# A change to a kernel

A Trainium2 kernel in raw Bass. Each change is traced through the code before it is run; then its result is given, and at the end why.

## The inputs

From the reference program:

~~~python
D_MODEL = 1024
BATCH = 1
SEQ = 256
DEPTH = 4
N_MIXERS = 3
N_GDN = (DEPTH + 2) // 3
N_SB = (DEPTH + 1) // 3
N_DSA = DEPTH // 3
D_FF = 2816
NORM_EPS = 1e-6
ROPE_THETA = 500000.0
Q_BLOCK = 128
GDN_HEADS = 8
GDN_HEAD_DIM = 128
GDN_DIM = GDN_HEADS * GDN_HEAD_DIM
GDN_CONV = 4
GDN_CHUNK = 64
GDN_IN = 4 * GDN_DIM + 2 * GDN_HEADS
SB_HEADS = 8
SB_HEAD_DIM = 128
SB_DIM = SB_HEADS * SB_HEAD_DIM
DSA_HEADS = 8
DSA_Q_RANK = 384
DSA_KV_RANK = 256
DSA_ROPE_DIM = 32
DSA_NOPE_DIM = 96
DSA_QK_DIM = DSA_ROPE_DIM + DSA_NOPE_DIM
DSA_V_DIM = 128
DSA_IDX_HEADS = 8
DSA_IDX_DIM = 64
DSA_TOPK_MAX = 256
DSA_IN = DSA_Q_RANK + DSA_KV_RANK + DSA_ROPE_DIM + DSA_IDX_DIM + DSA_IDX_HEADS
DEPTH_2 = 2
GRID_W = 64
CTX_LEN = 256
HEAD_DIM = 64
NA_HEADS = D_MODEL // 2 // HEAD_DIM
NA_WIN_ROWS = 8
NA_WIN_COLS = 16
DIFF_HEAD_DIM = 64
DIFF_V_DIM = 2 * DIFF_HEAD_DIM
DIFF_HEADS = D_MODEL // 2 // DIFF_V_DIM
NA_WIDTH = NA_HEADS * HEAD_DIM
DIFF_V_WIDTH = DIFF_HEADS * DIFF_V_DIM
def setup_inputs(seed=0):
    out = dict(first_inputs(seed))
    for name, value in second_inputs(seed + 1).items():
        if name != "x":
            out[name + "_2"] = value
    return out
def setup_inputs(seed=0):
    import zlib
    import numpy as np
    out = dict(_drawn_inputs(seed))
    spreads = {}
    factors = {'dsa_ckv_norm': 7.393, 'na_rpb_2': 5.021}
    for name, (base, spread) in spreads.items():
        noise = np.random.default_rng([zlib.crc32(name.encode()), seed]).standard_normal(out[name].shape)
        drawn = base * np.exp(spread * noise) if base else spread * noise
        out[name] = jnp.asarray(drawn.astype(out[name].dtype))
    for name, factor in factors.items():
        out[name] = (out[name] * factor).astype(out[name].dtype)
    return out
~~~

## The kernel

This version passes the check below. Parts that the changes do not touch are left out, as marked.

~~~python
from contextlib import ExitStack
import numpy as np
import concourse.bass as bass
from concourse import mybir
F32, F32R = mybir.dt.float32, mybir.dt.float32r
ALU, ACT, AX = mybir.AluOpType, mybir.ActivationFunctionType, mybir.AxisListType
P = 128
T = 256
D = 1024
KC = D // P
F = 2816
STEPS = F // 256
SLOTS = 3
PW = KC * 256
# ... lines 15 to 41 left out
MOD_OPS = ["ffn2_0", "ffn1_1", "ffn2_1", "ffn1_2", "ffn2_2", "ffn1_3"]
MOD_PIECES = 2 * 9 * KC // 2
MOD_EACH = MOD_PIECES // len(MOD_OPS)
CTX_CHUNKS = 5 * KC
MOD_JOBS = [(m, w) for m in range(MOD_PIECES) for w in range(2 if 2 * m < CTX_CHUNKS else 1)]
def mod_jobs(name):
    f = MOD_OPS.index(name)
    return [g for g, (m, _) in enumerate(MOD_JOBS) if m // MOD_EACH == f]
# ... lines 50 to 60 left out
def piece_banks(kind):
    if kind == "ffn":
        return {f"gu{s}1": 3 * s if s else 1 for s in range(STEPS)}
    return PIECES_OF[kind]() if kind in PIECES_OF else {}
GDN_ORDER = [0, 1, 4, 5, 8, 9, 2, 3, 6, 7, 10, 11, 12, 13, 14, 15]
def gdn_uses():
    u = ["gates", "cols"]
    for half in range(2):
        u += [f"D{half}{p}" for p in range(2)] + [f"ss{half}{p}" for p in range(4)]
# ... lines 70 to 124 left out
def column_table():
    widths = []
    for i in range(4):
        widths += [(f"ffn1_norm{i}", KC), (f"mix_norm{i}", KC), (f"ffn2_norm{i}", KC)]
    widths += [("final_norm", KC), ("final_g", KC), ("c", 2 * KC)]
    for l in range(2):
        widths += [(f"mod_b{l}", 9 * KC)] + [(f"norm_g{l}{s}", KC) for s in range(3)]
# ... lines 132 to 134 left out
    widths += [("diff_subln_g", 1), ("diff_lambda", 256), ("conv_w", 3 * KC)]
# ... lines 136 to 148 left out
def bank_uses(kind, prm):
    if kind == "ffn":
        return ["row0", "row1"] * ("l" in prm) + [f"{n}" for s in range(STEPS) for n in (f"gu{s}0", f"gu{s}1", f"t{s}")]
# ... lines 152 to 158 left out
PIECES = dict(ffn=3 * STEPS, final=0, mod=0, rows=0, gdn=21, sb=16, dsa=13, attn=24, conv=16)
# ... lines 160 to 169 left out
class Chain:
    def __init__(self, eng, sem):
        self.eng, self.sem, self.n, self.at = eng, sem, 0, lambda c: c
    def mark(self, ins):
        ins.then_inc(self.sem, 1)
        self.n += 1
    def wait(self):
        self.eng.wait_ge(self.sem, self.at(self.n))
    def link(self, ins):
        self.mark(ins)
        self.wait()
def build(nc, wts, vec_d, const_d, x_d, c_d, bias_d, mods_d, rows_d, out, ops):
    starts, use, total = schedule(ops)
    with ExitStack() as ctx:
        def sb(name, shape, dt=F32):
            return ctx.enter_context(nc.sbuf_tensor(name, shape, dt))
        def sem(name):
            return ctx.enter_context(nc.semaphore(name))
# ... lines 188 to 190 left out
        x = sb("x", [P, 2, D])
        c = sb("c", [P, 2, D])
        h = sb("h", [P, KC, T])
        h_hi = sb("h_hi", [P, KC, T], F32R)
        h_lo = sb("h_lo", [P, KC, T], F32R)
        hid_hi = sb("hid_hi", [P, 2, 2, T], F32R)
        hid_lo = sb("hid_lo", [P, 2, 2, T], F32R)
        row = sb("row", [P, D])
# ... lines 199 to 201 left out
        der = sb("der", [P, 2, 2, 9 * KC])
        rstd = sb("rstd", [P, NB])
        arena = sb("arena", [P, ARENA])
        wrk = ctx.enter_context(nc.psum_tensor("wrk", [P, BANKS, NB], F32))
        acc = ctx.enter_context(nc.psum_tensor("acc", [P, BANKS, NB], F32))
        silu_cc = sb("silu_cc", [P, KC, 2])
# ... lines 208 to 227 left out
        gated_out = area(14336, NB)
        last_row = area(4096, D)
        g_q, g_k, g_z, g_v = area(0, KC, T), area(2048, KC, T), area(4096, KC, T), c[:].rearrange("p t d -> p (t d)").rearrange("p (a b) -> p a b", b=T)
        g_lt, g_u, g_vi, g_xs = (area(6144 + 1024 * q, 8, P) for q in range(4))
        g_u0, g_s = g_xs[:, 0:4, :], g_xs[:, 4:8, :]
        g_lts = area(10240, 2, 8, P)
        g_eg = g_lts[:, 1, 0:4, :]
        g_ed = g_u.rearrange("p a b -> p (a b)").rearrange("p (a b) -> p a b", b=T)
        g_rq, g_rk = (v.rearrange("p a b -> p (a b)").rearrange("p (a b) -> p a b", b=T) for v in (g_vi, g_xs))
        g_qk, g_bv, g_kd = area(12288, HALF, T), area(13312, 8, P), area(14336, HALF, P)
        g_rows = area(14848, T)[0:40, :]
        s_q, s_k, s_v = area(0, KC, T), area(2048, KC, T), area(4096, 2, D)
        s_l, s_sp, s_att = area(6144, 2, T + P), area(6912, 2, T + P), area(7680, 3, T + P)
        d_c, d_q, d_k, d_v = area(0, 8, T), area(2048, 8, T), area(4096, 8, T), area(6144, 2, D)
        d_qi, d_r, d_tmp, d_t = area(8192, 4, T), area(9216, T), area(9472, NB), area(9984, 2, T + P)
        d_score, d_mask, d_p, d_pt = area(10752, T + P), area(11136, T + P), area(11520, 3, T + P), area(12672, 2, T + P)
        v_u, v_cg, v_bg, v_v = area(0, 2, 2, T), area(1024, 2, 2, T), area(2048, 2, 2, T), area(3072, 2, T)
        n_q, n_k, n_v = area(0, 4, T), area(1024, 4, NB), area(3072, 4, NB)
        f_q, f_k, f_v = area(5120, 4, T), area(6144, 4, NB), area(8192, 4, NB)
        a_p, a_p1, a_pt, a_tmp = area(10240, 3, NB), area(11776, 2, NB), area(12800, 2, NB), area(13824, NB)
        f_sq, f_rr = area(5120, 4 * T), area(6144, 4 * T)
        m_raw, m_prod = area(3072, 2, PW), area(3072 + 2 * PW, 2, PW)
        m_rows = c
        n_bias = g_v
        landed = [sem(f"landed{i}") for i in range(SLOTS)]
        loaded = sem("loaded")
        hi_ready = sem("hi_ready")
        lo_ready = sem("lo_ready")
        w_used = sem("w_used")
        filled = sem("filled")
        taken = sem("taken")
        side_taken = sem("side_taken")
        acc_full = sem("acc_full")
        x_new = sem("x_new")
        c_new = sem("c_new")
        c_loaded = sem("c_loaded")
        rstd_ready = sem("rstd_ready")
        xn_ready = sem("xn_ready")
        turned = sem("turned")
        n_hi_ready = sem("n_hi_ready")
        n_lo_ready = sem("n_lo_ready")
        der_ready = sem("der_ready")
        row_loaded = sem("row_loaded")
        h_ready = sem("h_ready")
        h_hi_ready = sem("h_hi_ready")
        h_lo_ready = sem("h_lo_ready")
# ... lines 274 to 280 stand in the diff
        stored = sem("stored")
        act_steps = sem("act_steps")
        dve_steps = sem("dve_steps")
        named = {}
        def stage(name):
            if name not in named:
                named[name] = sem(name)
            return named[name]
        def before(i, what):
            if what == "h":
                return sum(H_SPLIT[k] for k, _, _ in ops[:i])
            if what == "h_written":
                return sum(H_WRITTEN[k] for k, _, _ in ops[:i])
            if what == "norm":
                return sum(norms(k) for k, _, _ in ops[:i])
            if what == "turn":
                return sum(TURNS[k] for k, _, _ in ops[:i])
            if what == "xn":
                return 2 * sum(TURNS[k] for k, _, p in ops[:i] if not late(k, p))
            if what == "acc":
                return sum(ACC_FULL[k] for k, _, _ in ops[:i])
            if what == "ffn":
                return sum(k == "ffn" for k, _, _ in ops[:i])
            if what == "x":
                return 4 * sum(k in UPDATES and p.get("x") == "x" for k, _, p in ops[:i])
            if what == "c":
                return 4 * sum(k in UPDATES and p.get("x") == "c" for k, _, p in ops[:i])
            if what == "gdn_ops":
                return sum(k == "gdn" for k, _, _ in ops[:i])
            if what in PIECES:
                return sum(k == what for k, _, _ in ops[:i])
            raise KeyError(what)
        def mods_before(i):
            return sum(len(mod_jobs(name)) for _, name, _ in ops[:i] if name in MOD_OPS)
        def late(kind, prm):
            return kind == "ffn" and "a" in prm
        def follower(i):
            j = i + 1
            while j < len(ops) and not TURNS[ops[j][0]]:
                j += 1
            ok = j < len(ops) and late(ops[j][0], ops[j][2]) and all(k not in UPDATES for k, _, _ in ops[i + 1:j])
            return j if ok and ops[j][2]["x"] == ops[i][2]["x"] else None
        def turned_bank(i, t, half, nth=0):
            return 4 * (before(i, "turn") + nth) + 2 * t + half + 1
        def tok(t):
# ... lines 326 to 329 left out
        def scale_cols(prm, k):
# ... lines 331 to 333 left out
            j = 3 * prm["s"] * KC + k
            return der[:, prm["l"], w, j + KC:j + KC + 1], der[:, prm["l"], w, j:j + 1]
# ... lines 336 to 377 left out
        def _(pe):
# ... lines 379 to 386 left out
            def across(ns, o, h_at=None, n_at=None, kc=KC):
# ... lines 388 to 399 left out
            def along(ns, o, kc=KC):
# ... lines 401 to 431 left out
            def gate_rows(i, name, prm):
                pe.wait_ge(der_ready, 1)
                w, j = (0 if prm["x"] == "x" else 1), (3 * prm["s"] + 2) * KC
                for r in range(2):
                    o = bank(use[name, f"row{r}"])
                    for q in range(4):
                        v = der[:, prm["l"], w, j + 4 * r + q:j + 4 * r + q + 1].to_broadcast([P, P])
                        m = nc.tensor.matmul(o[:, q * P:(q + 1) * P], v, cst("ident"), start=True, stop=True)
                    m.then_inc(filled, 1)
            def ffn(i, name, prm):
# ... lines 442 to 444 left out
                def gate_up(s, p, t):
# ... lines 446 to 451 left out
                    for q in range(4):
                        k, w = 4 * p + q, slice(q * NB, (q + 1) * NB)
                        m = products(o, h_hi[:, k, tok(t)], h_lo[:, k, tok(t)], w_hi[:, n % SLOTS, w], w_lo[:, n % SLOTS, w], k == 0, k == KC - 1)
# ... lines 455 to 465 left out
                def down(s, t, half):
                    n, q = ns + (3 * s + 4 if s < STEPS - 1 else 3 * s + 2), s % 2
                    pe.wait_ge(lo_ready, n + 1)
                    pe.wait_ge(taken, use[name, f"t{s}"] + 1)
                    for j in range(2):
                        w = slice(j * D + half * NB, j * D + (half + 1) * NB)
                        m = products(acc[:, 2 * t + half, :], hid_hi[:, q, j, tok(t)], hid_lo[:, q, j, tok(t)],
                                     w_hi[:, n % SLOTS, w], w_lo[:, n % SLOTS, w], s == 0 and j == 0, s == STEPS - 1 and j == 1)
                    if t == 1 and half == 1:
                        m.then_inc(w_used, 1)
                    elif s == STEPS - 1:
# ... lines 477 to 485 left out
                for s in range(1, STEPS):
# ... lines 487 to 493 left out
                    if s == STEPS - 1:
# ... lines 495 to 498 left out
                down(STEPS - 1, 0, 0)
                down(STEPS - 1, 0, 1)
                if nxt:
                    turn(nxt, 0, 0)
                down(STEPS - 1, 1, 0)
                if nxt:
                    turn(nxt, 0, 1)
                down(STEPS - 1, 1, 1)
            def rows(i, name, prm):
                pe.wait_ge(silu_c, 1)
                for r in range(4):
                    o, w = bank(use[name, f"row{r}"]), r // 2
                    for q in range(4):
                        v = silu_cc[:, 4 * (r % 2) + q, w:w + 1].to_broadcast([P, P])
# ... lines 513 to 518 left out
            def out_part(i, ns, h_at, n, t, wait=False, qs=range(4)):
                kh, half = n // 2, n % 2
                pe.wait_ge(lo_ready, ns + n + 1)
                for q in qs:
# ... lines 523 to 525 left out
                    m = products(acc[:, 2 * t + half, :], h_hi[:, k, tok(t)], h_lo[:, k, tok(t)], w_hi[:, s, w], w_lo[:, s, w], k == 0, k == KC - 1)
# ... lines 527 to 545 left out
            def gdn(i, name, prm):
# ... lines 547 to 552 left out
                def side(f, part):
# ... lines 554 to 557 left out
                    for q in range(4 * part, 4 * part + 4):
                        for b in range(2):
                            c0 = q * 256 + b * P
                            m = products(o[:, b * T:(b + 1) * T], w_hi[:, s, c0:c0 + P], w_lo[:, s, c0:c0 + P],
                                         h_hi[:, q, :], h_lo[:, q, :], q == 0 and b == 0, q == KC - 1)
# ... lines 563 to 575 left out
                def row_of(label, heads, r):
                    o = put(label)
                    for b, n in enumerate(heads):
                        pick = cst("ident", 32 * r + n, 32 * r + n + 1)[0:40, :].to_broadcast([40, P])
# ... lines 580 to 587 left out
                def prepare(half, first, second, third, fourth):
                    k, heads = 2 * g + half, range(half * HALF, half * HALF + HALF)
                    pairs = (heads[0:2], heads[2:4])
                    for p in range(2):
                        row_of(f"D{half}{p}", pairs[p], 0)
# ... lines 593 to 726 left out
            def dsa(i, name, prm):
# ... lines 728 to 781 left out
                grouped(ns + 7, 2, 3, D, [f"k{p}" for p in range(4)])
                grouped(ns + 8, 2, 3, D, [f"v{p}" for p in range(4)], along_=True)
# ... lines 784 to 876 left out
        def _(act):
            steps = Chain(act, act_steps)
            nc.scalar.preload_act_table_set("natural_log_exp_and_others")
            def fn(o, i, f, **kw):
                return nc.scalar.activation(o, i, f, **kw)
            def hi(ns):
                act.wait_ge(landed[ns % SLOTS], 16 * (ns // SLOTS + 1))
                if ns >= SLOTS:
                    act.wait_ge(w_used, ns - SLOTS + 1)
                fn(w_hi[:, ns % SLOTS, :], raw[:, ns % SLOTS, :], ACT.Copy).then_inc(hi_ready, 1)
            done = [0]
            def split_to(ns):
                while done[0] <= min(ns, total["ns"] - 1):
                    hi(done[0])
                    done[0] += 1
            def frees(u):
                if u:
                    act.wait_ge(taken, u)
            def statistics(i, nth=0, src=None):
                xs, ready, count = src or stream(i)
                if xs is c and not count:
                    act.wait_ge(c_loaded, 16)
                for t in range(2):
                    if count:
                        act.wait_ge(ready, count - 2 + 2 * t)
                    steps.link(fn(h_tok[:, t, :], xs[:, t, :], ACT.Square, accum_out=stat[:, t:t + 1]))
                    steps.link(fn(stat[:, t:t + 1], stat[:, t:t + 1], ACT.Ln, scale=1.0 / D, bias=EPS))
                    fn(stat[:, 2 + t:3 + t], stat[:, t:t + 1], ACT.Exp, scale=-0.5).then_inc(rstd_ready, 1)
            def turned_high(i, t, half, nth=0, prm=None):
                prm = prm or ops[i][2]
                act.wait_ge(turned, turned_bank(i, t, half, nth))
                for b in range(4):
                    k = 4 * half + b
                    a, shift = scale_cols(prm, k)
                    v, o = acc[:, 2 * t + half, b * P:(b + 1) * P], h_hi[:, k, tok(t)]
                    m = fn(o, v, ACT.Copy, scale=a) if shift is None else fn(o, v, ACT.Identity, scale=a, bias=shift)
                m.then_inc(n_hi_ready, 1)
            def turned_high_all(i, nth=0, prm=None):
                for t in range(2):
                    for half in range(2):
                        turned_high(i, t, half, nth, prm)
            def gate_rows(i, name):
                for r in range(2):
                    u = use[name, f"row{r}"]
                    wait_full(act, name, f"row{r}")
                    frees(u)
                    fn(row[:, r * NB:(r + 1) * NB], wrk[:, u % BANKS, :], ACT.Copy).then_inc(taken, 1)
            def h_high(h0, w0, ks=range(KC)):
# ... lines 925 to 938 stand in the diff
                split_to(ns + 1)
                if scaled:
                    turned_high_all(i)
                    split_to(ns + 2)
                    statistics(i)
                else:
                    statistics(i)
                    turned_high_all(i)
                    gate_rows(i, name)
                    split_to(ns + 2)
                nc.scalar.preload_act_table_set("silu_and_others")
                def silu_gate(s, t):
                    wait_full(act, name, f"gu{s}{t}")
                    v = wrk[:, use[name, f"gu{s}{t}"] % BANKS, 0:256]
                    m = fn(e_gate[:, t, :], v, ACT.Silu, scale=stat[:, 2 + t:3 + t]) if scaled else fn(e_gate[:, t, :], v, ACT.Silu)
                    m.then_inc(e_ready, 1)
# ... lines 955 to 978 stand in the diff
            def rows(i, name, prm):
                act.wait_ge(h_ready, before(i, "h_written"))
                for r in range(4):
                    u = use[name, f"row{r}"]
                    wait_full(act, name, f"row{r}")
                    frees(u)
                    fn(m_rows[:, r // 2, (r % 2) * NB:(r % 2 + 1) * NB], wrk[:, u % BANKS, :], ACT.Copy).then_inc(taken, 1)
            def mod(i, name, prm):
                pass
            def final(i, name, prm):
                statistics(i)
            def gdn(i, name, prm):
                ns, g, j = starts[i]["ns"], before(i, "gdn_ops"), prm["j"]
                bk = lambda label: wrk[:, use[name, label] % BANKS, :]
                full = lambda label: wait_full(act, name, label)
                done_ = lambda label: act.wait_ge(taken, use[name, label] + 1)
                opening(i)
                full("gates")
                frees(use[name, "gates"])
                b = bk("gates")
                steps.mark(fn(rstd[32:40, 0:T], b[32:40, 0:T], ACT.Exp, scale=-1.0))
                fn(rstd[0:8, T:NB], b[0:8, 0:T], ACT.Identity, bias=col(f"gdn_dt_bias{j}")[0:8]).then_inc(taken, 1)
                done_("gates")
                steps.link(fn(rstd[0:8, 0:T], rstd[0:8, T:NB], ACT.Abs))
                steps.link(fn(rstd[0:8, 0:T], rstd[0:8, 0:T], ACT.Exp, scale=-1.0))
                steps.mark(fn(rstd[0:8, 0:T], rstd[0:8, 0:T], ACT.Ln, bias=1.0))
                fn(small[0:8, 40:41], col(f"gdn_a_log{j}")[0:8], ACT.Exp).then_inc(stage("gdn_gate_parts"), 1)
                steps.wait()
                nc.scalar.preload_act_table_set("silu_and_others")
                a0 = 16 * g
                wq = lambda p, b, tap: col(f"gdn_conv{j}", tap * 24 + 2 * p + b)
                dst = (g_q, g_k, g_v)
                def take(f):
                    p, v = GDN_ORDER[f], acc[:, f % BANKS, :]
                    act.wait_ge(w_used, ns + 1 + f + 1)
                    if p >= 12:
                        act.wait_ge(side_taken, a0 + f)
                        fn(g_z[:, 2 * (p - 12):2 * (p - 12) + 2, :].rearrange("p a b -> p (a b)"), v, ACT.Copy).then_inc(side_taken, 1)
                        return
                    for b in range(2):
                        m = fn(dst[p // 4][:, 2 * (p % 4) + b, :], v[:, b * T:(b + 1) * T], ACT.Copy, scale=wq(p, b, 3))
                        if b == 0:
                            steps.mark(m)
                    m.then_inc(stage("gdn_tap"), 1)
                def silu(f):
# ... lines 1024 to 1037 left out
                def copy_out(label, to):
                    full(label)
                    frees(use[name, label])
                    fn(flat(to), bk(label), ACT.Copy).then_inc(taken, 1)
                def prepare(half):
# ... lines 1043 to 1047 left out
                    for p in range(2):
                        full(f"D{half}{p}")
                        v = bk(f"D{half}{p}").rearrange("p (a b) -> p a b", b=T)[:, :, P:T]
                        fn(g_eg[:, 2 * p:2 * p + 2, :], v, ACT.Exp).then_inc(stage("gdn_eg"), 1)
                    done_(f"D{half}1")
# ... lines 1053 to 1061 left out
                def invert(half, jobs):
                    for a, grp in enumerate("AB"):
                        copy_out(f"vt{half}{grp}", g_vi[:, 4 * a:4 * a + 4, :])
                    for lv in range(len(LEVELS)):
                        for a, grp in enumerate("AB"):
                            copy_out(f"X{half}{lv}{grp}", g_xs[:, 4 * a:4 * a + 4, :])
                        jobs(lv)
# ... lines 1069 to 1145 left out
            def sb(i, name, prm):
# ... lines 1147 to 1150 left out
                for n in range(HEADS + 2):
# ... lines 1152 to 1163 left out
                    if n >= 2:
                        act.wait_ge(taken, use[name, f"o{n - 2}"] + 1)
                        fn(h_hi[:, n - 2, :], h[:, n - 2, :], ACT.Copy).then_inc(h_hi_ready, 1)
                split_to(ns + 16)
            def dsa(i, name, prm):
# ... lines 1169 to 1198 left out
                for n in range(HEADS + 2):
                    if n < HEADS:
                        act.wait_ge(stage("dsa_max"), n + 1)
                        st = 32 + 8 * (n % 2)
                        for t, (a, b) in enumerate(((0, P), (P, BLK))):
                            v = d_p[:, n % 3, a:b]
                            m = fn(v, v, ACT.Exp, bias=small[:, st + t:st + t + 1], accum_out=small[:, st + 2 + t:st + 3 + t])
# ... lines 1206 to 1208 left out
                    if 1 <= n <= HEADS:
# ... lines 1210 to 1213 left out
                        fn(d_pt[:, (n - 1) % 2, :], bk(f"t{n - 1}")[:, 0:BLK], ACT.Copy).then_inc(taken, 1)
                    if n >= 2:
                        held(f"o{n - 2}")
                        fn(h_hi[:, n - 2, :], h[:, n - 2, :], ACT.Copy).then_inc(h_hi_ready, 1)
                split_to(ns + 13)
            def attn(i, name, prm):
# ... lines 1220 to 1235 left out
                for n in range(len(UNITS) + 2):
                    st = 32 + 8 * (n % 2)
                    if n < len(UNITS):
# ... lines 1239 to 1242 left out
                        fn(a_p[:, n % 3, :], bk(f"s{n}"), ACT.Exp, bias=small[:, st:st + 1],
                           accum_out=small[:, st + 2:st + 3]).then_inc(taken, 1)
                        if n < NDIFF:
                            fn(a_p1[:, n % 2, :], bk(f"r{n}"), ACT.Exp, bias=small[:, st + 1:st + 2],
                               accum_out=small[:, st + 3:st + 4]).then_inc(taken, 1)
                    if 1 <= n <= len(UNITS):
# ... lines 1249 to 1252 left out
                        fn(a_pt[:, (n - 1) % 2, :], bk(f"t{n - 1}"), ACT.Copy).then_inc(taken, 1)
# ... lines 1254 to 1263 left out
                    if n == SUBLN + 1:
                        act.wait_ge(stage("at_d"), 1)
                        fn(h_hi[:, 0:4, :], h[:, 0:4, :], ACT.Copy).then_inc(h_hi_ready, 4)
                    if n >= NDIFF + 2 and (n - 2 - NDIFF) % 4 == 3:
                        k = 4 + (n - 2 - NDIFF) // 4
                        act.wait_ge(taken, use[name, f"o{n - 2}"] + 1)
                        fn(h_hi[:, k, :], h[:, k, :], ACT.Copy).then_inc(h_hi_ready, 1)
                split_to(ns + 24)
            def conv(i, name, prm):
# ... lines 1273 to 1275 left out
                for p in range(4):
                    for k, (n, place) in enumerate((("cg", v_cg), ("bg", v_bg))):
# ... lines 1278 to 1282 left out
                        fn(place[:, p % 2, :, :].rearrange("p a b -> p (a b)"), wrk[:, use[name, f"{n}{p}"] % BANKS, :],
                           ACT.Copy).then_inc(taken, 1)
# ... lines 1285 to 1289 left out
            fn(small[:, 0:2 * KC], col("c", 0, 2 * KC), ACT.Exp, scale=-1.0).then_inc(silu_e, 1)
            for i, (kind, name, prm) in enumerate(ops):
                if kind in ("gdn", "sb", "dsa") and mods_before(i):
                    act.wait_ge(mod_sums, mods_before(i))
# ... lines 1294 to 1298 left out
        def _(dve):
            steps = Chain(dve, dve_steps)
            tt, ts, stt = nc.vector.tensor_tensor, nc.vector.tensor_scalar, nc.vector.scalar_tensor_tensor
            def lo(ns):
                dve.wait_ge(hi_ready, ns + 1)
                tt(w_lo[:, ns % SLOTS, :], raw[:, ns % SLOTS, :], w_hi[:, ns % SLOTS, :].bitcast(F32),
                   ALU.subtract).then_inc(lo_ready, 1)
            done = [0]
            def split_to(ns):
                while done[0] <= min(ns, total["ns"] - 1):
                    lo(done[0])
                    done[0] += 1
            def h_low(h0, k):
                dve.wait_ge(h_hi_ready, h0 + k + 1)
                tt(h_lo[:, k, :], h[:, k, :], h_hi[:, k, :].bitcast(F32), ALU.subtract).then_inc(h_lo_ready, 1)
            lowered_early = set()
            def turned_low(i, t, half, nth=0, prm=None):
                if (i, t, half, nth) in lowered_early:
                    return
                lowered_early.add((i, t, half, nth))
                prm = prm or ops[i][2]
                at = turned_bank(i, t, half, nth)
                dve.wait_ge(n_hi_ready, at)
                shifts = scale_cols(prm, 0)[1] is not None
                for b in range(4):
                    k = 4 * half + b
                    v, o = acc[:, 2 * t + half, b * P:(b + 1) * P], shifted[:, b, :] if shifts else h_lo[:, k, tok(t)]
                    m = stt(o, v, scale_cols(prm, k)[0], h_hi[:, k, tok(t)].bitcast(F32), ALU.mult, ALU.subtract)
                    if shifts:
                        steps.mark(m)
                if shifts:
                    steps.wait()
                    for b in range(4):
                        k = 4 * half + b
                        m = ts(h_lo[:, k, tok(t)], shifted[:, b, :], scale_cols(prm, k)[1], None, ALU.add)
                        if b < 3:
                            steps.mark(m)
                m.then_inc(n_lo_ready, 1)
                if shifts:
                    dve.wait_ge(n_lo_ready, at)
            def turned_low_all(i, nth=0, prm=None):
                for t in range(2):
                    for half in range(2):
                        turned_low(i, t, half, nth, prm)
            def normalise(i, nth=0, src=None):
                xs = (src or stream(i))[0]
# ... lines 1345 to 1350 stand in the diff
                e0, hid0 = 2 * STEPS * before(i, "ffn"), STEPS * before(i, "ffn")
                if scaled:
                    for t, half in ((0, 0), (0, 1), (1, 0)):
                        turned_low(i, t, half)
                    split_to(ns + 1)
                    turned_low(i, 1, 1)
                    split_to(ns + 2)
                    dve.wait_ge(rstd_ready, 2 * before(i, "norm") + 2)
                else:
                    normalise(i)
                    split_to(ns)
                    turned_low_all(i)
                    split_to(ns + 2)
                def gated(s, t):
                    u = use[name, f"gu{s}{t}"]
                    dve.wait_ge(e_ready, e0 + 2 * s + t + 1)
                    up = wrk[:, u % BANKS, 256:512]
                    if scaled:
                        stt(hid[:, t, :], up, stat[:, 2 + t:3 + t], e_gate[:, t, :], ALU.mult, ALU.mult).then_inc(taken, 1)
                    else:
                        tt(hid[:, t, :], up, e_gate[:, t, :], ALU.mult).then_inc(taken, 1)
                def hid_low(s):
# ... lines 1373 to 1389 stand in the diff
            def rows(i, name, prm):
                pass
            def mod(i, name, prm):
                dve.wait_ge(mod_sums, mods_before(i))
                parts = [(0, 0, 9 * KC), (0, 1, CTX_CHUNKS), (1, 0, 9 * KC)]
                for l, w, n in parts:
                    steps.mark(tt(der[:, l, w, 0:n], der[:, l, w, 0:n], col(f"mod_b{l}", 0, n), ALU.add))
                steps.wait()
                for l, w, n in parts:
                    for s in range(3):
                        j = 3 * s * KC
                        if j + 2 * KC <= n:
                            v = der[:, l, w, j + KC:j + 2 * KC]
                            steps.mark(stt(v, v, 1.0, col(f"norm_g{l}{s}", 0, KC), ALU.add, ALU.mult))
                        if s != 1 and j + 3 * KC <= n:
                            v = der[:, l, w, j + 2 * KC:j + 3 * KC]
                            m = ts(v, v, 0.5, None, ALU.mult)
                            if (l, s) == (1, 2):
                                m.then_inc(der_ready, 1)
                            else:
                                steps.mark(m)
                dve.wait_ge(der_ready, 1)
            def final(i, name, prm):
                xs, seen, count = stream(i)
                last = prm["a"] == "final_g"
                r = last_row if last else row
                dve.wait_ge(row_loaded, 32 if last else 16)
                for t in range(2):
                    dve.wait_ge(rstd_ready, 2 * before(i, "norm") + t + 1)
                    stt(xs[:, t, :], xs[:, t, :], stat[:, 2 + t:3 + t], r[:] if r is row else r, ALU.mult, ALU.mult).then_inc(seen, 2)
            def add_out(i, third, fourth):
                kind, name, prm = ops[i]
                xs, seen = stream(i)[:2]
                a0, nxt = before(i, "acc"), follower(i)
                for b in range(4):
                    t, half = b // 2, b % 2
                    if b < ACC_FULL[kind]:
                        dve.wait_ge(acc_full, a0 + b + 1)
                    else:
                        dve.wait_ge(w_used, (third if b == 2 else fourth) + 1)
                    v = xs[:, t, half * NB:(half + 1) * NB]
                    if "l" in prm:
                        if b == 0:
                            dve.wait_ge(taken, use[name, "row1"] + 1)
                        if b:
# ... lines 1435 to 1437 left out
                    elif kind == "ffn":
                        stt(v, acc[:, b, :], 0.5, v, ALU.mult, ALU.add).then_inc(seen, 1)
# ... lines 1440 to 1449 left out
            def gdn(i, name, prm):
# ... lines 1451 to 1461 left out
                steps.link(stt(rstd[0:8, 0:T], rstd[0:8, T:NB], 0.0, rstd[0:8, 0:T], ALU.max, ALU.add))
# ... lines 1463 to 1472 left out
                def taps(f):
# ... lines 1474 to 1476 left out
                    for tap in (2, 1, 0):
                        s = 3 - tap
                        for b in range(2):
                            v = dst[p // 4][:, 2 * (p % 4) + b, :]
                            m = stt(v[:, s:T], acc[:, f % BANKS, b * T:(b + 1) * T - s], wq(p, b, tap), v[:, s:T], ALU.mult, ALU.add)
# ... lines 1482 to 1502 left out
                def prepare(half, jobs):
                    k, n0 = 2 * g + half, half * HALF
                    for p in range(2):
                        label = f"D{half}{p}"
# ... lines 1507 to 1515 left out
                    for r, a in ((0, g_q), (1, g_k)):
                        dve.wait_ge(stage("gdn_rr"), 2 * k + r + 1)
                        v, w = flat(a[:, n0:n0 + HALF, :]), flat((g_rq, g_rk)[r])
                        if r == 0:
                            stt(v, v, HD ** -0.5, w, ALU.mult, ALU.mult).then_inc(stage("gdn_qk"), 1)
# ... lines 1521 to 1524 left out
                    steps.mark(tt(tiles, tiles, cst("causal").unsqueeze(1).to_broadcast([P, 8, P]), ALU.mult))
                    jobs(0)
# ... lines 1527 to 1539 left out
                    jobs(1)
# ... lines 1541 to 1548 left out
                    jobs(2)
# ... lines 1550 to 1562 left out
                    jobs(3)
                    dve.wait_ge(taken, use[name, f"tr{half}2"] + 1)
                    steps.link(tt(g_u, g_lt, cst("levels", 0, P).unsqueeze(1).to_broadcast([P, 8, P]), ALU.mult))
                    tt(g_u, cst("ident").unsqueeze(1).to_broadcast([P, 8, P]), g_u, ALU.subtract).then_inc(stage("gdn_u1"), 1)
                def invert(half, jobs):
                    for lv in range(len(LEVELS)):
# ... lines 1569 to 1576 left out
                        jobs(lv)
                def states(half, after_r, after_o):
# ... lines 1579 to 1581 left out
                    for b in range(HALF):
                        v = g_bv[:, 2 * b + 1, :]
                        m = stt(v, bk(l_)[:, b * P:(b + 1) * P], minus_beta_col(n0 + b, 1), v, ALU.mult, ALU.add)
# ... lines 1585 to 1599 left out
                def gated(half, q):
# ... lines 1601 to 1603 left out
                    for b in range(2):
                        stt(h[:, n + b, :], g_v[:, n + b, :], col(f"gdn_norm{j}"), g_z[:, n + b, :], ALU.mult, ALU.mult).then_inc(h_ready, 1)
# ... lines 1606 to 1641 left out
            def sb(i, name, prm):
# ... lines 1643 to 1655 left out
                strict2 = cst("strict").unsqueeze(1).to_broadcast([P, 2, P])
                for n in range(HEADS + 2):
                    if n < HEADS:
                        z, sp, lb = bk(f"z{n}")[:, 0:T + P], s_sp[:, n % 2, :], s_att[:, n % 3, :]
                        dve.wait_ge(stage("sb_l"), e + n + 1)
                        steps.link(stt(sp, z, 0.0, s_l[:, n % 2, :], ALU.max, ALU.add))
# ... lines 1662 to 1696 left out
            def dsa(i, name, prm):
# ... lines 1698 to 1708 left out
                stt(d_c[:, 6, :], d_c[:, 6, :], col("dsa_kidx_norm"), d_r, ALU.mult, ALU.mult).then_inc(stage("dsa_ki"), 1)
                for k in range(5):
                    g_ = col("dsa_cq_norm", k) if k < 3 else col("dsa_ckv_norm", k - 3)
                    stt(h[:, k, :], d_c[:, k, :], g_, rstd[:, (k // 3) * T:(k // 3 + 1) * T], ALU.mult, ALU.mult).then_inc(h_ready, 1)
# ... lines 1713 to 1736 left out
                for n in range(HEADS):
                    after(f"lg{n}")
                    for t, (a, b) in enumerate(((0, P), (P, BLK))):
# ... lines 1740 to 1742 left out
                        else:
                            if t == 0:
                                dve.wait_ge(stage("dsa_score"), n)
                            m = stt(d_score[:, a:b], d_t[:, n % 2, a:b], w_, d_score[:, a:b], ALU.mult, ALU.add)
# ... lines 1747 to 1750 left out
                for p in range(4):
                    full(f"k{p}")
                    kr = d_c[:, 5, :].unsqueeze(1).to_broadcast([P, 2, T])
# ... lines 1754 to 1815 left out
            def attn(i, name, prm):
# ... lines 1817 to 1867 left out
                for n in range(len(UNITS) + 2):
# ... lines 1869 to 1884 left out
                    if n < len(UNITS):
# ... lines 1886 to 1888 left out
                        if two:
                            steps.mark(tt(small[:, st + 6:st + 7], small[:, st + 5:st + 6], small[:, 59:60], ALU.mult))
                            steps.link(ts(p_, p_, small[:, st + 4:st + 5], None, ALU.mult))
                            stt(p_, a_p1[:, n % 2, :], small[:, st + 6:st + 7], p_, ALU.mult, ALU.add).then_inc(stage("at_p"), 1)
                        else:
                            ts(p_, p_, small[:, st + 4:st + 5], None, ALU.mult).then_inc(stage("at_p"), 1)
                    if n == SUBLN + 1:
                        dve.wait_ge(stage("at_rr"), 1)
                        v = h[:, 0:4, :].rearrange("p a b -> p (a b)")
                        stt(v, v, small[:, 58:59], f_rr, ALU.mult, ALU.mult).then_inc(stage("at_d"), 1)
# ... lines 1899 to 1904 left out
            def conv(i, name, prm):
                ns, h0, l = starts[i]["ns"], before(i, "h"), prm["l"]
                bk = lambda label: wrk[:, use[name, label] % BANKS, :]
                tap = lambda t, k: col("conv_w", t * KC + k)
                opening(i)
                for p in range(4):
# ... lines 1911 to 1915 left out
                    for t, (a, b) in ((1, (0, 0)), (0, (1, 0)), (2, (0, 1))):
                        for k in range(2):
# ... lines 1918 to 1920 left out
                            else:
                                dve.wait_ge(dve_steps, steps.n - 1)
                                steps.mark(stt(dst, src, tap(t, 2 * p + k), dst, ALU.mult, ALU.add))
                    split_to(ns + 3 * p + 3)
                    split_to(ns + 3 * p + 4)
                    dve.wait_ge(taken, use[name, f"bg{p}"] + 1)
                    steps.wait()
                    tt(h[:, 2 * p:2 * p + 2, :], v_v, v_bg[:, p % 2, :, :], ALU.mult).then_inc(h_ready, 2)
                    if p < 3:
                        split_to(ns + 3 * p + 5)
                split_to(ns + 13)
                for k in range(KC):
                    h_low(h0, k)
                split_to(ns + 16)
                add_out(i, ns + 14, ns + 15)
            dve.wait_ge(loaded, 16 * LOADS)
            dve.wait_ge(silu_e, 1)
            e = small[:, 0:2 * KC]
            steps.link(ts(e, e, 1.0, None, ALU.add))
            steps.link(nc.vector.reciprocal(e, e))
            tt(silu_cc[:].rearrange("p a b -> p (a b)"), e, col("c", 0, 2 * KC), ALU.mult).then_inc(silu_c, 1)
            for i, (kind, name, prm) in enumerate(ops):
                if kind in ("gdn", "sb", "dsa") and mods_before(i):
                    dve.wait_ge(mod_sums, mods_before(i))
                dict(ffn=ffn, rows=rows, mod=mod, final=final, gdn=gdn, sb=sb, dsa=dsa, attn=attn, conv=conv
                     )[kind](i, name, prm)
        @block.gpsimd
        def _(pool):
            def gdn(i, name, prm):
                g = before(i, "gdn_ops")
                for half in range(2):
                    k = 2 * g + half
                    pool.wait_ge(stage("gdn_u1"), k + 1)
                    for lv in range(len(LEVELS)):
                        if lv >= 2:
                            u = use[name, f"X{half}{lv - 2}B"]
                            wait_full(pool, name, f"X{half}{lv - 2}B")
                        nc.gpsimd.tensor_tensor(g_lts[:, lv % 2], g_lt, cst("levels", (lv + 1) * P, (lv + 2) * P).unsqueeze(1).to_broadcast([P, 8, P]),
                                                ALU.mult).then_inc(stage("gdn_lts"), 1)
            def modulation(i, name):
                f, each = MOD_OPS.index(name), MOD_EACH
                if f == 0:
                    pool.wait_ge(taken, use["rows", "row3"] + 1)
                pool.wait_ge(x_new, before(i, "x"))
                def load(m):
                    pool.dma_start(m_raw[:, m % 2, :], mods_d[m]).then_inc(mod_landed[m % 2], 16)
                end = (f + 1) * each
                load(f * each)
# ... lines 1969 to 1982 stand in the diff
                pool.wait_ge(turned, turned_bank(i, 1, 1, 1))
                def load(n):
                    if n >= 4:
                        wait_full(pool, name, f"s{UNITS.index(('near', n - 4, 1))}")
                    pool.dma_start(n_bias[:, 2 * (n % 4):2 * (n % 4) + 2, :], bias_d[n]).then_inc(came[n % 4], 16)
                for n in range(4):
                    load(n)
                for n in range(HEADS):
                    pool.wait_ge(came[n % 4], 16 * (n // 4 + 1))
                    b = n_bias[:, 2 * (n % 4):2 * (n % 4) + 2, :]
                    mask = cst("na_mask")[:, 0:T].unsqueeze(1).to_broadcast([P, 2, T])
                    nc.gpsimd.tensor_tensor(b, b, mask, ALU.add).then_inc(stage("at_bias"), 1)
                    if n >= 3 and n + 1 < HEADS:
                        load(n + 1)
            pool.wait_ge(loaded, 16 * LOADS)
            for i, (kind, name, prm) in enumerate(ops):
                if kind == "gdn":
                    gdn(i, name, prm)
                if kind == "attn":
                    attn(i, name, prm)
                if name in MOD_OPS:
                    modulation(i, name)
def chunks(v):
    return np.asarray(v).reshape(-1, P).T
def pieces(w):
    k, n = w.shape
    p = w.reshape(k // P, P, n // 256, 256).transpose(2, 1, 0, 3).reshape(n // 256, P, -1)
    return np.pad(p, ((0, 0), (0, 0), (0, PW - p.shape[2])))
def flat_piece(w):
    p = w.reshape(w.shape[0] // P, P, w.shape[1]).transpose(1, 0, 2).reshape(1, P, -1)
    return np.pad(p, ((0, 0), (0, 0), (0, PW - p.shape[2])))
def ffn_pieces(gate, up, down):
    both = np.stack([w.reshape(2, 4, P, STEPS, 256) for w in (gate, up)], 4)
    g = both.transpose(3, 0, 2, 1, 4, 5).reshape(STEPS, 2, P, PW)
    d = down.reshape(STEPS, 2, P, D).transpose(0, 2, 1, 3).reshape(STEPS, P, PW)
    order = [g[0]]
    for s in range(1, STEPS):
        order += [g[s], d[s - 1:s]]
    return order + [d[STEPS - 1:]]
def out_pieces(w):
    return w.reshape(2, 4, P, 2, NB).transpose(0, 3, 2, 1, 4).reshape(4, P, PW)
def constants():
    a = {}
    i, j = np.arange(P)[:, None], np.arange(P)[None, :]
    a["ident"] = i == j
# ... lines 2028 to 2095 left out
def gdn_weights(prm, a):
    w, w_out = a["gdn_w_in"][prm["j"]], a["gdn_w_out"][prm["j"]]
    n = HEADS * HD
    gates = np.zeros((D, 256), np.float32)
# ... lines 2100 to 2102 left out
def dsa_weights(prm, a):
    j = prm["j"]
    w = a["dsa_w_in"][j]
    proj = np.zeros((D, 8 * P), np.float32)
# ... lines 2107 to 2113 left out
    return [pieces(proj), flat_piece(a["dsa_w_qidx"][j]), flat_piece(uq[:, 0:512]), flat_piece(uq[:, 512:1024]),
            flat_piece(uk.reshape(256, D)), flat_piece(a["dsa_w_uv"][j]), out_pieces(a["dsa_w_out"][j])]
# ... lines 2116 to 2126 left out
def mod_pieces(w):
    w = w.transpose(0, 2, 1).reshape(MOD_PIECES, 2, P, D)
    return np.ascontiguousarray(w.transpose(0, 2, 1, 3)).reshape(MOD_PIECES, P, 2 * D)
# ... lines 2130 to 2136 left out
def kernel(**inputs):
# ... lines 2138 to 2140 left out
    token_major = lambda t: np.ascontiguousarray(t[0].reshape(2, P, D).transpose(1, 0, 2))
    arrays = dict(
# ... lines 2143 to 2149 left out
        rows=np.ascontiguousarray(np.broadcast_to(np.stack([a["final_norm"], a["final_g_2"]]), (P, 2, D))),
# ... lines 2151 to 2153 left out
    out = nc.dram_tensor("out", (P, 2, D), F32, kind="ExternalOutput").ap()
    build(nc, *tensors, out, OPS)
    r = run_bass_kernel_spmd(nc, [{f"in_{n}": v for n, v in arrays.items()}], core_ids=[0])
    return r.results[0]["out"].transpose(1, 0, 2).reshape(T, D)[None]
~~~

## The check

Each version is built for the chip and then run in the instruction-level simulator with its race detector on. The run must end, and the outputs must be finite and agree with the reference within bounds. A version can fail by a data race, a semaphore race, a deadlock, NaN or inf, wrong values, a read of memory that it has not written, or a refusal by the build. The simulator fills memory that was never written with NaN and refuses most reads of bytes that still belong to an earlier tile.

## Change 1, to the kernel above

~~~diff
--- before.py
+++ after.py
@@ -274,7 +274,6 @@
         e_ready = sem("e_ready")
         hid_hi_ready = sem("hid_hi_ready")
         mod_landed = [sem(f"mod_landed{q}") for q in range(2)]
-        mod_products = sem("mod_products")
         mod_sums = sem("mod_sums")
         silu_c = sem("silu_c")
         silu_e = sem("silu_e")
@@ -925,14 +924,6 @@
                 for k in ks:
                     act.wait_ge(h_ready, w0 + k + 1)
                     fn(h_hi[:, k, :], h[:, k, :], ACT.Copy).then_inc(h_hi_ready, 1)
-            def modulation(g):
-                m, w = MOD_JOBS[g]
-                l = 2 * m // (9 * KC)
-                act.wait_ge(mod_products, g + 1)
-                for b in range(2):
-                    v, j = m_prod[:, g % 2, b * D:(b + 1) * D], 2 * m + b - l * 9 * KC
-                    ins = fn(v, v, ACT.Copy, accum_out=der[:, l, w, j:j + 1])
-                ins.then_inc(mod_sums, 1)
             def ffn(i, name, prm):
                 ns = starts[i]["ns"]
                 scaled = late("ffn", prm)
@@ -955,24 +946,17 @@
                 def hid_high(s):
                     wait_full(act, name, f"t{s}")
                     fn(hid_hi[:, s % 2, :, :], wrk[:, use[name, f"t{s}"] % BANKS, :].rearrange("p (a b) -> p a b", b=T), ACT.Copy).then_inc(hid_hi_ready, 1)
-                jobs = mod_jobs(name) if name in MOD_OPS else []
-                share = lambda s: len(jobs) * max(s - 1, 0) // (STEPS - 2)
                 act.wait_ge(rstd_ready, 2 * before(i, "norm") + 2)
                 silu_gate(0, 0)
                 silu_gate(0, 1)
                 split_to(ns + 3)
                 for s in range(1, STEPS):
-                    mine = jobs[share(s - 1):share(s)]
                     split_to(ns + 3 * s + 1)
                     hid_high(s - 1)
                     split_to(ns + 3 * s + 2)
-                    for g in mine[:2]:
-                        modulation(g)
                     silu_gate(s, 0)
                     silu_gate(s, 1)
                     split_to(ns + 3 * s + 3)
-                    for g in mine[2:]:
-                        modulation(g)
                 hid_high(STEPS - 1)
                 nc.scalar.preload_act_table_set("natural_log_exp_and_others")
                 split_to(ns + 3 * STEPS + 1)
@@ -1345,6 +1329,16 @@
                 for t in range(2):
                     dve.wait_ge(rstd_ready, 2 * (before(i, "norm") + nth) + t + 1)
                     ts(h_tok[:, t, :], xs[:, t, :], stat[:, 2 + t:3 + t], None, ALU.mult).then_inc(xn_ready, 1)
+            def modulation(g):
+                m, w = MOD_JOBS[g]
+                l = 2 * m // (9 * KC)
+                dve.wait_ge(mod_landed[m % 2], 16 * (m // 2 + 1))
+                if g:
+                    dve.wait_ge(mod_sums, g)
+                for b in range(2):
+                    j = 2 * m + b - l * 9 * KC
+                    ins = stt(m_prod[:, b, 0:D], m_raw[:, m % 2, b * D:(b + 1) * D], 1.0, m_rows[:, w, :], ALU.mult, ALU.mult, accum_out=der[:, l, w, j:j + 1])
+                ins.then_inc(mod_sums, 1)
             def ffn(i, name, prm):
                 ns = starts[i]["ns"]
                 scaled = late("ffn", prm)
@@ -1373,17 +1367,24 @@
                     dve.wait_ge(hid_hi_ready, hid0 + s + 1)
                     tt(hid_lo[:, s % 2, :, :], wrk[:, use[name, f"t{s}"] % BANKS, :].rearrange("p (a b) -> p a b", b=T),
                        hid_hi[:, s % 2, :, :].bitcast(F32), ALU.subtract).then_inc(taken, 1)
+                jobs = mod_jobs(name) if name in MOD_OPS else []
+                share = lambda s: len(jobs) * max(s - 1, 0) // (STEPS - 2)
                 gated(0, 0)
                 gated(0, 1)
                 split_to(ns + 3)
                 for s in range(1, STEPS):
+                    mine = jobs[share(s - 1):share(s)]
                     split_to(ns + 3 * s + 1)
                     hid_low(s - 1)
+                    for g in mine[:1]:
+                        modulation(g)
                     split_to(ns + 3 * s + 2)
                     gated(s, 0)
                     gated(s, 1)
                     if s < STEPS - 1:
                         split_to(ns + 3 * s + 3)
+                    for g in mine[1:]:
+                        modulation(g)
                 hid_low(STEPS - 1)
                 split_to(ns + 3 * STEPS)
                 add_out(i, ns + 3 * STEPS - 1, ns + 3 * STEPS - 1)
@@ -1969,14 +1970,8 @@
                 load(f * each + 1)
                 for g in mod_jobs(name):
                     m, w = MOD_JOBS[g]
-                    pool.wait_ge(mod_landed[m % 2], 16 * (m // 2 + 1))
-                    if g >= 2:
-                        pool.wait_ge(mod_sums, g - 1)
-                    halves = lambda a: a.rearrange("p (a b) -> p a b", b=D)
-                    nc.gpsimd.tensor_tensor(halves(m_prod[:, g % 2, :]), halves(m_raw[:, m % 2, :]),
-                                            m_rows[:, w, :].unsqueeze(1).to_broadcast([P, 2, D]), ALU.mult).then_inc(mod_products, 1)
                     if m + 2 < end and (g + 1 == len(MOD_JOBS) or MOD_JOBS[g + 1][0] != m):
-                        pool.wait_ge(mod_products, g + 1)
+                        pool.wait_ge(mod_sums, g + 1)
                         load(m + 2)
             def attn(i, name, prm):
                 came = [sem(f"bias_landed{q}") for q in range(4)]
~~~

### Trace

1. The diff, hunk by hunk.
- Semaphore hunk: `mod_products` goes. `mod_landed[0..1]` and `mod_sums` stay.
- ACT helper: `modulation(g)` goes. It waited for `mod_products`, copied `m_prod` in place with `accum_out=der[...]`, and incremented `mod_sums`.
- ACT `ffn`: `jobs`, `share`, `mine` and both calls go.
- DVE helper: a new `modulation(g)` waits `mod_landed` and `mod_sums`, multiplies `m_raw` by `m_rows` into `m_prod[:, b, 0:D]`, accumulates into `der`, and increments `mod_sums`.
- DVE `ffn`: the job split moves here, as `mine[:1]` after `hid_low` and `mine[1:]` at the end of a step.
- Pool: the product and its waits go. The reload waits `mod_sums >= g + 1`.

2. Job counts. `MOD_PIECES` = 2·9·8/2 = 72, and `MOD_EACH` = 12. `CTX_CHUNKS` = 40, so m = 0..19 have two jobs and m = 20..71 have one, 92 in all. Per op: `ffn2_0` has 24, `ffn1_1` has 16 + 4 = 20, and the other four have 12 each. That sums to 92.

3. Does DVE run each job once? With `STEPS` = 11, `share(s) = len·max(s-1,0)//9`. For 24 jobs: s=1 gives [0:0], s=2 gives [0:2], s=3 gives [2:5], s=6 gives [10:13], s=10 gives [21:24]. The slices join and end at `len(jobs)`. `mine[:1]` and `mine[1:]` cover each slice in order, so g ascends across ops.

4. Operands. `m_raw[:, m % 2, b*D:(b+1)*D]` is [128, 1024] from a row of PW = 2048, and b=1 ends at 2048. `m_rows[:, w, :]` is c, [128, 1024]. `m_prod[:, b, 0:D]` has the same shape. `accum_out` is [128, 1] fp32. All are SBUF and start at partition 0, so the different-quadrant hang described in the Trainium skill's VectorE page cannot arise. The value is (raw·1.0)·row. The accumulator is taken to sum along the free dimension and overwrite its target, as ACT's did. The printed lines show no other DVE `accum_out`, so this remains the unconfirmed point. Column `j = 2m + b - 72l`: m=35 gives j = 70, 71 with l = 0, and m=36 gives l = 72//72 = 1, j = 0. This is the removed formula.

5. Memory. `m_raw` spans arena 3072..7167. `m_prod` starts at 7168, and the two halves written are 7168..8191 and 9216..10239, inside the former footprint. No space is added.

6. Does m_rows exist before DVE reads it? ACT writes it in `rows` with `.then_inc(taken, 1)`. The removed Pool product stood behind `pool.wait_ge(taken, use["rows", "row3"] + 1)`, and DVE has no such wait of its own. Pool keeps it at f == 0 ahead of `load(0)`. DVE's g=0 waits `mod_landed[0] >= 16`, an increment that only that load makes. So ACT write → `taken` → Pool → DMA → DVE is a chain, and the suspicion closes. Later jobs follow in DVE order.

7. Can DVE scribble on arena bytes that a mixer still uses? Pool waits `x_new >= before(i, "x")` before loading, and DVE's first job waits for that load. The old product had the same predecessor. Between two MOD ops, DVE has also issued the preceding `add_out` itself, behind PE's `acc_full`.

8. Slot reuse of m_raw. First trips: m=0 has g=0,1, m=1 has g=2,3. Pool issues `load(0)` and `load(1)`. At g=1, `MOD_JOBS[2][0]` = 1 ≠ 0, so it waits `mod_sums >= 2`, then calls `load(2)` into slot 0. The second stt of g=1 carries that increment. VectorE is a strict FIFO queue by the Trainium skill's TensorE page, and the b=0 stt precedes it, so both reads are over. Middle: m=20 is g=40. Pool waits for 41 and loads m=22 into slot 0, and DVE's g=42 waits `mod_landed[0] >= 16·12 = 192`, which is the twelfth load of that slot. Last: m=71 is g=91, needing `mod_landed[1] >= 16·36 = 576`, and 36 odd pieces give 576.

9. Slot reuse across ops. Pool no longer reads m_raw, so for m = 10, 11 it waits on nothing (`m + 2 < 12` fails) and walks on to `ffn1_1`. Could `load(12)` overwrite slot 0 while DVE reads m=10? `pool.wait_ge(x_new, before(i, "x"))` includes the four increments of `ffn2_0`, made in `add_out`, which stands after every modulation of that op in DVE's program. The wait closes it. The same holds for m = 24, 36, 48 and 60.

10. Two DMAs on one semaphore? `mod_landed[0]` gets its increments for m+2 only after `mod_sums` shows that DVE passed its wait for m, or after `x_new` across ops. No early increments can fill a DVE wait. `mod_sums` is now incremented only by DVE, one per job, and its waits at `g` and `g + 1` are monotone.

11. m_prod reuse. Job g rewrites the same two halves as g-1. `if g: dve.wait_ge(mod_sums, g)` waits for g-1's last stt, and b=0 and b=1 within a job are disjoint. ACT no longer reads m_prod.

12. Waits removed with ACT's block. ACT can run ahead of the jobs. It next overwrites the jobs' arena bytes or c in a mixer, where `act.wait_ge(mod_sums, mods_before(i))` stands for gdn, sb and dsa: 44 before mix 1, 92 before the last gdn. That protects m_raw, m_prod, and m_rows (which is g_v). DVE has the same wait, and Pool's gdn write starts only after `gdn_u1` from DVE. `der` is read in `mod` after `dve.wait_ge(mod_sums, mods_before(i))`. The sync queue's lines are left out, so its loads into `last_row` and c cannot be checked directly.

13. Deadlock? Job g on DVE needs a load. That load needs `mod_sums` from an earlier job, or an `x_new` and `taken` already due before this op. A stalled DVE delays `taken` and `lo_ready` for PE and ACT, but neither Pool nor the DMA waits on anything they produce during this ffn. Pool's loop waits for g+1 only before m+2, while m+1 is already in flight. No cycle forms.

14. Leftovers. The printed lines hold no remaining `mod_products`. DVE's helper uses `stt`, `m_raw`, `m_rows`, `m_prod` and `der`, all bound outside it. The added instructions leave `taken` and `dve_steps` counts alone, since only `mod_sums` is touched.

15. Weighing. No fault stands. The riskiest new access is DVE's read of m_raw against the next op's load, closed by `pool.wait_ge(x_new, before(i, "x"))`. Next is m_rows, closed through `mod_landed`. What remains is the accumulator behaviour of step 4 and the unseen sync lines. The forecast is that the version passes.

Verdict before the run: it passes the check (chance of passing: 88 in 100).

### Result

The version passed the check. It also gave the right result on a Trainium2 chip.

## Why change 1 passed

A near version failed with a data race:

~~~text
RaceCondition: Single-core race (core 0)
WRITE(arena) without proper synchronization with prior op WRITE(arena) which is DVE instruction #387, but this WRITE is only synchronized with DVE instructions through #384.
Prior Instruction I-26838 : DVE TensorScalarPtr wait:S[mod_landed0]>=16 out=[dt.float32@arena_set+7168:[[15104, 128], [1, 1024]], dt.float32@der_set:[[288, 128], [1, 1]]] in=[dt.float32@arena_set+3072:[[15104, 128], [1, 1024]], 1, dt.float32@c_set:[[2048, 128], [1, 1024]]] op0=AluOpType.mult reverse0=False op1=AluOpType.mult reverse1=False apply_transpose=False is_tensor_scalar_addr=False is_scalar_tensor_tensor=True is_tensor_tensor_scan=False negate_second_output=False 
[cut]
~~~

From that version to this one:

~~~diff
--- before.py
+++ after.py
@@ -1334,4 +1334,6 @@
                 l = 2 * m // (9 * KC)
                 dve.wait_ge(mod_landed[m % 2], 16 * (m // 2 + 1))
+                if g:
+                    dve.wait_ge(mod_sums, g)
                 for b in range(2):
                     j = 2 * m + b - l * 9 * KC
~~~

The easiest place to break is the scratch output. Every job writes the same bytes, `m_prod[:, b, 0:D]`, whatever g is. In the kernel before the change Pool wrote `m_prod[:, g % 2, :]`, behind `pool.wait_ge(mod_sums, g - 1)` from g = 2 on, so two buffers and that wait protected it.

The new DVE helper has one buffer, and `if g: dve.wait_ge(mod_sums, g)` keeps it right. Count g of `mod_sums` arrives with the b = 1 product of job g-1, and the b = 0 product was issued before it.

The near version lacks only those two lines. The message names the prior write: `mod_landed0`>=16, output at arena+7168, input at arena+3072. That is job 0, b = 0. The later write is cut off. It is likely job 1, b = 0, which waits for the same `mod_landed[0]` value and so learns nothing about job 0. Its writer was synchronized through DVE #384, short of #387.

The rule comes from the message: program order on DVE does not count as synchronization between two writes. The VectorE page warns of unsynchronized same-engine read-after-write, not of this write-after-write. No printed line reads `m_prod` afterwards. Whether the near version harms a chip was not run.

The trace in hindsight. The forecast was right. Step 11 decided it: `if g: dve.wait_ge(mod_sums, g)` closes the reuse of the scratch halves, the very lines the near version lacks. Step 15 ranked `m_raw` and `m_rows` above it and left it out. The counts hold on recounting: 92 jobs, 44 and 92 before the mixers, 192 and 576 on `mod_landed`.

Step 8 rests partly on inference: a strict FIFO queue is stated, but that the b = 0 product is finished when b = 1 increments is drawn from it. Step 4's doubt about the DVE `accum_out` is settled by the simulator and the chip run. Steps 9 and 12 leaned on the left-out op list, and step 12 also on the left-out sync lines. The check found no fault there.

To carry over. When work moves to DVE and its double-buffered scratch shrinks to one buffer, check that a wait that covers the previous write, or an explicit drain, stands before each rewrite, even on the same engine and even if nobody reads the scratch.
